# A change to a kernel

A Trainium2 kernel in raw Bass. Each change is traced through the code before it is run; then its result is given, and at the end why.

## The inputs

From the reference program:

~~~python
D_MODEL = 2048
BATCH = 1
SEQ = 256
DEPTH = 1
N_MEM = 256
NORM_EPS = 1e-6
SSD_WIDTH = D_MODEL // 2
SSD_HEAD_DIM = 64
SSD_HEADS = SSD_WIDTH // SSD_HEAD_DIM
SSD_GROUPS = 2
SSD_HEADS_PER_GROUP = SSD_HEADS // SSD_GROUPS
SSD_STATE = 128
SSD_CONV = 4
SSD_CHUNK = 128
SSD_CONV_DIM = SSD_WIDTH + 2 * SSD_GROUPS * SSD_STATE
SSD_IN = SSD_WIDTH + SSD_CONV_DIM + SSD_HEADS
RWKV_WIDTH = D_MODEL - SSD_WIDTH
RWKV_HEAD_DIM = 64
RWKV_HEADS = RWKV_WIDTH // RWKV_HEAD_DIM
RWKV_DECAY_RANK = 96
RWKV_AAA_RANK = 96
RWKV_GATE_RANK = 256
RWKV_IN = 3 * RWKV_WIDTH + RWKV_DECAY_RANK + RWKV_AAA_RANK + RWKV_GATE_RANK
RWKV_LN_EPS = 64e-5
MIX_WIDTH = SSD_WIDTH + RWKV_WIDTH
D_IN = SSD_IN + RWKV_IN
XATTN_HEADS = 4
XATTN_HEAD_DIM = D_MODEL // XATTN_HEADS
D_FF = 4 * D_MODEL
GRID_W = 64
CTX_LEN = 256
D_MIX = D_MODEL
HEAD_DIM = 128
NA_WIDTH = D_MIX // 2
NA_HEADS = NA_WIDTH // HEAD_DIM
NA_KH = 8
NA_KW = 16
FN_WIDTH = D_MIX // 4
FN_GROUPS = 4
HY_ORDER = 2
HY_BANDS = 16
def setup_inputs(seed=0):
    out = dict(first_inputs(seed))
    for name, value in second_inputs(seed + 1).items():
        if name != "x":
            out[name + "_2"] = value
    return out
def setup_inputs(seed=0):
    import zlib
    import numpy as np
    out = dict(_drawn_inputs(seed))
    spreads = {}
    factors = {'norm_mix_g': 2.709,
     'ssd_conv_b': 6.753,
     'ssd_norm_g': 4.999,
     'rwkv_w2': 7.308,
     'rwkv_a0': 4.184,
     'rwkv_k_k': 4.581,
     'rwkv_k_a': 3.123,
     'rwkv_ln_w': 8.0,
     'rwkv_ln_b': 8.0,
     'norm_x_g': 8.0,
     'norm_mem_g': 8.0,
     'norm_ffn_g': 3.398,
     'final_norm_g': 2.852,
     'norm1_g_2': 8.0,
     'norm2_g_2': 21.844,
     'na_rpb_2': 64.0,
     'hy_conv_b_2': 40.078,
     'hy_b1_2': 7.274,
     'hy_b2_2': 8.0,
     'hy_freq_2': 8.0,
     'hy_bias_2': 8.0,
     'mix_norm_g_2': 35.392,
     'ffn_conv_b_2': 24.304,
     'final_norm_g_2': 20.679}
    for name, (base, spread) in spreads.items():
        noise = np.random.default_rng([zlib.crc32(name.encode()), seed]).standard_normal(out[name].shape)
        drawn = base * np.exp(spread * noise) if base else spread * noise
        out[name] = jnp.asarray(drawn.astype(out[name].dtype))
    for name, factor in factors.items():
        out[name] = (out[name] * factor).astype(out[name].dtype)
    return out
~~~

## The kernel

This version passes the check below. Parts that the changes do not touch are left out, as marked.

~~~python
from contextlib import ExitStack
from itertools import accumulate, islice
import concourse.bass as bass
from concourse import mybir
F32 = mybir.dt.float32
F32R = mybir.dt.float32r
ACT = mybir.ActivationFunctionType
ALU = mybir.AluOpType
AX_X = mybir.AxisListType.X
ADD, SUB, MUL, MAX, MIN = ALU.add, ALU.subtract, ALU.mult, ALU.max, ALU.min
P = 128
T = 256
# ... lines 13 to 25 stand in the diff
CN = 512
# ... lines 27 to 37 left out
    out, at = {}, 0
# ... lines 39 to 42 left out
class Count:
    def __init__(self, sem, by):
        self.sem, self.by, self.n, self.points, self.total = sem, by, 0, {}, 0
    def up(self, *points):
        self.n += self.by
        for point in points:
            self.points[point] = self.n
        return self.sem, self.by
    def at(self, *point):
        return self.sem, self.points.get(point[0] if len(point) == 1 else point, self.by)
    def now(self):
        return self.sem, self.n
    def end(self):
        return self.sem, max(self.total, self.by)
    def restart(self):
        self.total, self.n = self.n, 0
class Stage:
    def __init__(self, count, name):
        self.p, self.v, self.a, self.g = (count(f"{name}_{x}") for x in ("pe", "dve", "act", "pool"))
    def ended(self, e):
        if self.p.total:
            e.wait_ge(*self.p.end())
        if self.v.total:
            e.wait_ge(*self.v.end())
        if self.a.total:
            e.wait_ge(*self.a.end())
        if self.g.total:
            e.wait_ge(*self.g.end())
# ... lines 71 to 75 left out
class Side:
# ... lines 77 to 89 left out
    def beside(self, product, every=1.0):
        for weight in product:
            self.due = min(self.due, 0.0) + every * (1.0 if weight is None else weight)
            while self.due > 0 and self.parts:
                self.due -= self.step()
# ... lines 95 to 97 left out
    def rest(self):
        while self.parts:
            self.step()
def alternate(*parts):
    live = list(parts)
    while live:
        for part in list(live):
            got = next(part, "over")
# ... lines 106 to 114 stand in the diff
def part(steps, n):
    for _ in range(n):
        yield next(steps)
def weave(main, extra, per):
    n = 0
    for weight in main:
        yield weight
        n += 1
        if n % per == 0:
            for other in islice(extra, 2):
                yield other
# ... lines 126 to 134 left out
def build(nc, A_, out):
    top = ExitStack()
    with top:
        counts = []
        def count(name, by=1):
            counts.append(Count(top.enter_context(nc.semaphore("s_" + name)), by))
            return counts[-1]
        def landing(name):
            return count(name, 16)
        def scope(side="left"):
            st = ExitStack()
            return st, lambda name, shape, dt=F32: st.enter_context(nc.sbuf_tensor(name, shape, dt, side=side))
        base, new = scope()
        PSUM = top.enter_context(nc.psum_tensor("psum", [P, 8, 512], F32))
# ... lines 149 to 153 left out
        MT = new("mats", [P, len(MATS) * P])
# ... lines 155 to 158 left out
        ident, ones, bones = (MT[:, i * P:(i + 1) * P] for i in range(3))
        s1, new = scope()
        HX = new("h1", [P, 16, 2 * T], F32R)
        HH, HL = HX[:, :, 0:T], HX[:, :, T:2 * T]
        sm, new = scope()
        M1 = new("m1", [P, len(MATS1) * P + 2 * T])
        m1 = {n: M1[:, i * P:(i + 1) * P] for i, n in enumerate(MATS1)}
        rm128 = M1[:, len(MATS1) * P:len(MATS1) * P + T]
        RS2 = rm128
        rm64 = M1[:, len(MATS1) * P + T:len(MATS1) * P + 2 * T]
# ... lines 169 to 179 stand in the diff
        FW1 = new("hw1", [33, 64])
# ... lines 181 to 196 stand in the diff
        DTT = new("dtt", [P, 2, 16])
# ... lines 198 to 210 left out
        sx, new = scope()
        MX = new("mem0", [P, 16, T])
        TM2 = new("tm2", [P, 8, T])
        sx.close()
        sx, new = scope()
# ... lines 216 to 233 left out
        xt, new = scope("right")
        XT = new("xt", [P, 16, T])
        r0, new = scope("right")
        GX = new("g", [P, 16, 2 * T], F32R)
        GH, GL = GX[:, :, 0:T], GX[:, :, T:2 * T]
        s4, new = scope()
        TM = new("tm4", [P, 8, T])
        ACC = new("acc4", [P, T])
        AC2 = new("acc4b", [P, T])
# ... lines 243 to 248 stand in the diff
        QT = new("qt", [P, 16, T])
        PT = TM[:, 4:8, :].rearrange("p (a m) t -> p a m t", a=2)
        s5.close()
        r1, new = scope("right")
        CH = new("chi", [P, 16, T], F32R)
        CL = new("clo", [P, 16, T], F32R)
        s5, new = scope()
# ... lines 256 to 261 left out
        s6, new = scope()
# ... lines 263 to 266 left out
        s6c, new = scope()
# ... lines 268 to 270 left out
        s7, new = scope()
# ... lines 272 to 278 left out
        s8, new = scope()
# ... lines 280 to 286 left out
        s9, new = scope()
# ... lines 288 to 295 left out
        s4, new = scope()
# ... lines 297 to 304 left out
        GP = new("gp", [P, 4, T + 2])
# ... lines 306 to 310 left out
        def col(name, j=0, rows=P):
            return PK[0:rows, off[name] + j:off[name] + j + 1]
        def cols_of(name, j, n):
            return PK[:, off[name] + j:off[name] + j + n]
        w_in = [landing(f"chunk{i}") for i in range(NR)]
        hi, lo, mm = count("hi"), count("lo"), count("mm")
        ev_a, ev_v = count("evac_act"), count("evac_dve")
        ada = Stage(count, "ada")
# ... lines 319 to 325 stand in the diff
        d_bi = [landing("bi0"), landing("bi1")]
        fills = count("fills")
# ... lines 328 to 331 left out
        def plan(name, w, k0, kt, spans, by, together=1):
# ... lines 333 to 347 left out
        def cols(a, b, step=CN):
            return [(c, min(step, b - c)) for c in range(a, b, step)]
        def plan_ada(name, a, b):
            PL[name] = []
            for n in range(a, b):
                PL[name].append((n, []))
                for k in range(0, 16, 2):
                    PL[name][-1][1].append(chunk("ada_w_2", 0, k, 2, 512 * n, 512))
                    plain.add(len(chunks) - 1)
                    yield
        def made(steps):
# ... lines 359 to 377 stand in the diff
        made(plan("q2", "w_in_2", 0, 16, cols(0, 1024), "a"))
        made(plan("fh", "w_in_2", 0, 16, cols(3072, 5120), "a"))
        made(plan_ada("ada4", NA3, NA4))
# ... lines 381 to 404 left out
        def tile_of(g, q):
            return PSUM[:, 2 * (g % 2) + q // 2, (q % 2) * T:(q % 2) * T + T]
# ... lines 407 to 430 left out
        def stream(e, split, ahead, blocks, evac=None, post=None, carry=None, per=1, last=None):
# ... lines 432 to 449 left out
        def gemm_p(e, blocks, pairs, need, starts=None, carry=None):
# ... lines 451 to 479 left out
        def gemm_wide_p(e, blocks, X, need, carry=None):
# ... lines 481 to 508 left out
        def gemm_tok_p(e, blocks, lhs, need):
            for bi, (g, c0, n, ids) in enumerate(blocks):
                for i, k0, m in ids:
# ... lines 512 to 517 left out
                    for r, (XH, XL, sl) in enumerate(lhs):
                        o = tok_tile(g, r, n)
                        for kk in range(m):
                            k = k0 + kk
                            last = i == ids[-1][0] and kk == m - 1
# ... lines 523 to 544 left out
                        evac(e, g, r, bi, n, "blk" if r == nr - 1 else "part")
# ... lines 546 to 551 stand in the diff
            e.activation(sf[:, 1, 0:16], cols_of("c_ctx", 0, 16), ACT.Silu).then_inc(*ada.a.up("sf"))
        def ada_first_v(e):
# ... lines 554 to 560 stand in the diff
                for j in range(4):
                    x = e.matmul(PSUM[:, ada_bank(n), 2 * j:2 * j + 2], mo[:, 128 * j:128 * j + 128], CB[:, :], start=True, stop=True)
                x.then_inc(*ada.p.up(("mod", n)))
            for n, ids in PL[name]:
                for ci, (i, k0, m) in enumerate(ids):
                    if n == 0 and ci == 0:
                        e.wait_ge(*ada.g.at("sf"))
# ... lines 568 to 584 left out
        def ada_a(e, name, mo, hi_to, weight=None):
# ... lines 586 to 597 left out
        def ada_v(e, name, lo_to, weight=None):
            def modulation(n):
                e.wait_ge(*ada.p.at("mod", n))
                e.tensor_tensor(MOD[:, 4 * n:4 * n + 4, :], PSUM[:, ada_bank(n), 0:8].rearrange("p (n c) -> p n c", c=2),
                                bc(cols_of("ada_b", 4 * n, 4), 2, [P, 4, 2]), ADD).then_inc(*ada.v.up(("mod", n)))
            for n, ids in PL[name]:
                for ci, (i, k0, m) in enumerate(ids):
                    lo_to(e, reach(i, 2))
                    if ci == 6 and n > PL[name][0][0]:
                        modulation(n - 1)
                    yield weight
            modulation(PL[name][-1][0])
        def ada_g(e, name, weight=None):
            for _, ids in PL[name]:
                for _ in ids:
                    yield weight
        def norm_a(e, s, src, tmp, rs, n_eps, H, gain=None, shift=None, need=None):
# ... lines 615 to 650 left out
                e.tensor_tensor(tmp[:, 0:4, :], tmp[:, 0:4, :], tmp[:, 4:8, :], ADD).then_inc(*s.g.up(("sum", g)))
# ... lines 652 to 659 left out
        def norm_p(e, s, tmp, need=None):
# ... lines 661 to 677 left out
        def norm_v(e, s, src, tmp, rs, H, L, gain, shift, free=None, gains=None):
# ... lines 679 to 691 left out
        def normed_v(e, s, src, tmp, rs, H, L, gain, shift):
# ... lines 693 to 696 left out
            for g in range(4):
# ... lines 698 to 709 left out
                    yield
# ... lines 711 to 754 stand in the diff
                x = e.activation(HH[:, j, :], MX[:, j, :], ACT.Copy, scale=col("norm_mem_g", j))
            x.then_inc(*mem.a.up(("hi", g)))
        def mem_low(e, g):
            e.wait_ge(*mem.a.at("hi", g))
# ... lines 759 to 783 stand in the diff
            d = [HD[:, i, :] for i in range(3)]
            yield
            for layer, (wt, rhs) in enumerate(((FW1, ZT[:, :]), (FW2, d[2]))):
                if layer == 0:
                    e.wait_ge(*d_h1.at("all"))
                    e.wait_ge(*fn.a.at("rt"))
# ... lines 790 to 817 left out
        def spectrum_v(e):
# ... lines 819 to 848 left out
        def spectrum_a(e):
# ... lines 850 to 859 left out
            for o in range(2):
                yield
                for ri in range(2):
                    for f in range(2):
                        e.wait_ge(*spt.p.at("spec", o, ri, f))
# ... lines 865 to 886 stand in the diff
                if n > 1:
                    e.wait_ge(*ssd.a.at("xs", n - 2))
                e.tensor_scalar(b, XB[:, j, 3:T + 3], col("conv_w", 36 + j), None, MUL).then_inc(*ssd.v.up())
                for i in (2, 1, 0):
                    e.wait_ge(*ssd.v.now())
                    e.scalar_tensor_tensor(b, XB[:, j, i:i + T], col("conv_w", 12 * i + j), b, MUL, ADD).then_inc(*ssd.v.up(("conv", n)))
# ... lines 893 to 958 left out
            for b in range(4, 8):
                e.wait_ge(*ssd.p.at("yt", b))
                for j in (2 * b - 8, 2 * b - 7):
                    x = e.scalar_tensor_tensor(YS[:, j, :], XB[:, j, 3:T + 3], col("ssd_d", j),
                                               PSUM[:, b, (j % 2) * T:(j % 2) * T + T], MUL, ADD)
# ... lines 964 to 969 stand in the diff
                e.wait_ge(*ssd.a.at("rg", g))
                e.reciprocal(RGS[:, g, :], RGS[:, g, :]).then_inc(*ssd.v.up())
# ... lines 972 to 976 left out
        def ssd_a(e):
# ... lines 978 to 1018 left out
            for g in range(2):
                e.wait_ge(*ssd.v.at("gated"))
                e.activation(ZZ[:, 4 * g:4 * g + 4, :], YS[:, 4 * g:4 * g + 4, :], ACT.Square).then_inc(*ssd.a.up(("zsq", g)))
                yield
# ... lines 1023 to 1028 stand in the diff
            d = [DT[0:16, i, :] for i in range(4)]
# ... lines 1030 to 1113 left out
        def U(j):
            return RK[:, row(j), 1:T + 1]
# ... lines 1116 to 1140 left out
        def load_w2(e, hf):
            c = slice(512 * hf, 512 * hf + 512)
            e.dma_start(BT[0:96, 0, :], A_["rw2"][:, c]).then_inc(*d_w2.up())
            e.dma_start(KT[0:96, 0, :], A_["ra2"][:, c]).then_inc(*d_w2.up(("half", hf)))
        def mixing_g(e):
# ... lines 1146 to 1152 stand in the diff
        def half_g(e, hf):
# ... lines 1154 to 1216 left out
        def mixing_v(e, a, b):
            if a == 0:
                e.tensor_scalar(OK[:, :], cols_of("k_a", 0, 8), -1.0, 1.0, MUL, ADD).then_inc(*rw.v.up("ok"))
            for n in range(a, b):
                e.wait_ge(*rw.g.at("shift", n))
                for j in (2 * n, 2 * n + 1):
                    x = e.scalar_tensor_tensor(U(j), RING[n % 3][:, j % 2, :], col("mu", j), U(j), MUL, ADD)
                x.then_inc(*rw.v.up(("mix", n)))
                yield
# ... lines 1226 to 1250 left out
            e.tensor_tensor(RT[:, :, :], RT[:, :, :], rr, MUL).then_inc(*rw.v.up(("rt", hf)))
# ... lines 1252 to 1632 left out
            e.tensor_tensor(HL[:, 4 * g:4 * g + 4, :], mixed_of(g), HH[:, 4 * g:4 * g + 4, :].bitcast(F32), SUB).then_inc(*mx.v.up(("lo", g)))
        def add_v(e, name, g, q, t, what, scale=None):
            e.wait_ge(*mm.at("tile", g, q))
            for n, half in enumerate((second_of(g, q), first_of(g, q))):
                if n:
                    e.wait_ge(*ev_v.now())
                if scale is None:
                    x = e.tensor_tensor(XT[:, t, :], half, XT[:, t, :], ADD)
                else:
                    x = e.scalar_tensor_tensor(XT[:, t, :], half, scale(t), XT[:, t, :], MUL, ADD)
                x.then_inc(*(ev_v.up((what, g), ("x", name, t)) if n else ev_v.up()))
        def squares_a(e, name, t, acc, sq, key, gain=None):
# ... lines 1645 to 1664 left out
        def factor_p(e, name, acc, bank=4, key="acc"):
            e.wait_ge(*res.g.at(key, name, 15))
            e.matmul(PSUM[:, bank, 0:T], ones, acc, start=True, stop=True).then_inc(*res.p.up(("ss", key, name)))
# ... lines 1668 to 1756 left out
        def up_evac_v(e, i, g, q, t, what):
            r = RB[:, t % 4, :]
            e.wait_ge(*ev_a.at("up", i, t))
            e.tensor_tensor(r, first_of(g, q), r, ADD).then_inc(*ev_v.up((what, g)))
            if i == 0 and t == 0:
                e.wait_ge(*res.v.at("rs", "xo"))
            e.wait_ge(*ev_v.now())
            e.scalar_tensor_tensor(r, r, 0.0, RS[:, 0, :], MAX, MUL).then_inc(*ev_v.up(("up", i, t)))
        def up_evac_a(e, i, g, q, t, what):
            e.wait_ge(*mm.at("tile", g, q))
            if i == 0 and t == 0:
                xat.ended(e)
            if t > 3:
                e.wait_ge(*ff1.v.at("lo", i, t - 4))
            elif i:
                e.wait_ge(*ff1.v.at("lo", i - 1, 12 + t))
            e.activation(RB[:, t % 4, :], second_of(g, q), ACT.Copy).then_inc(*ev_a.up(("up", i, t)))
        def up_post_a(e, i, t):
            r = RB[:, t % 4, :]
            if t == 0:
                product_done(e, f"dn{i - 1}" if i else "xo")
            e.wait_ge(*ev_v.at("up", i, t))
            e.activation(r, r, ACT.Square).then_inc(*ff1.a.up())
            e.wait_ge(*ff1.a.now())
            e.activation(HH[:, t, :], r, ACT.Copy).then_inc(*ff1.a.up(("hi", i, t)))
        def up_post_v(e, i, t):
            e.wait_ge(*ff1.a.at("hi", i, t))
            e.tensor_tensor(HL[:, t, :], RB[:, t % 4, :], HH[:, t, :].bitcast(F32), SUB).then_inc(*ff1.v.up(("lo", i, t)))
        def both_squares_a(e, t):
            squares_a(e, "dn3", t, ACC[:, :], SQ2, "acc")
            squares_a(e, "dn3", t, AC2[:, :], TM, "acc2", lambda t: col("final_g", t))
# ... lines 1788 to 1873 left out
            e.tensor_tensor(BI[:, h % 2, :, :], BI[:, h % 2, :, :], MS[:, :, :], ADD).then_inc(*nat.g.up(("bias", h)))
# ... lines 1875 to 2032 left out
                e.tensor_tensor(GL[:, k:k + 4, :], Y2[:, k:k + 4, :], GH[:, k:k + 4, :].bitcast(F32), SUB).then_inc(*mgd.v.up(("lo", k)))
# ... lines 2034 to 2160 left out
            e.tensor_tensor(u, first_of(g, q), u, ADD).then_inc(*ev_v.up((what, g), ("gate", gt)))
# ... lines 2162 to 2209 left out
            e.tensor_tensor(FL[:, t, :], UB[:, t % 4, :], FH[:, t, :].bitcast(F32), SUB).then_inc(*ff2.v.up(("lo", gt)))
        def sync(e):
            e.dma_start(PK[:, :], A_["pack"]).then_inc(*d_pk.up("all"))
            e.dma_start(MT[:, :], A_["mats"]).then_inc(*d_mt.up("all"))
            for i in range(len(chunks)):
# ... lines 2215 to 2217 left out
                elif j >= 0:
                    e.wait_ge(*lo.at(j))
                e.dma_start(view(WRAW[i % NR], i), chunks[i][0]).then_inc(*w_in[i % NR].up())
            for j in range(3, 16, 4):
                e.wait_ge(*sn.v.at("final", j))
                e.dma_start(out[:, j - 3:j + 1, :], XT[:, j - 3:j + 1, :]).then_inc(*d_out.up())
# ... lines 2224 to 2238 stand in the diff
            side = Side(half_p(e, 0), half_p(e, 1))
            extra = ada_p(e, "ada1", MO0[:, :], WA)
            side.beside(weave(gemm_p(e, PL["xk"], [(HH, HL)], lambda e, k: e.wait_ge(*mem.v.at("lo", k // 4))), extra, WK), RW)
# ... lines 2242 to 2248 stand in the diff
            e.wait_ge(*rw.a.end())
            made(product)
            side = Side()
            e.wait_ge(*rw.v.end())
            for b in range(4):
                side.beside(gemm_wide_p(e, PL["xq"][2 * b:2 * b + 2], GX, lambda e, k: None if b else e.wait_ge(*res.v.at("lo", "out", k)),
                                        (lambda e, ci: ci == 3 and factor_p(e, "out", ACC[:, :])) if b == 0 else None), 1.4)
                side.parts.append(xhead_p(e, b))
            side.beside(gemm_wide_p(e, PL["xo"][0:2], HX, lambda e, k: e.wait_ge(*xat.v.at("o", 4 * (k // 4) + 3))), 2.0)
            side.rest()
# ... lines 2259 to 2268 stand in the diff
            side.beside(ada_p(e, "ada3", MO1))
            side.rest()
            e.wait_ge(*inn.v.at("lo", 3))
            e.wait_ge(*ctx.v.at("lo", 3))
            e.wait_ge(*ada.v.at("mod", NA3 - 1))
# ... lines 2274 to 2284 left out
            def rest():
                yield from merged_p(e, 0, 8, 1024)
                yield from fourier_p(e)
                yield from merged_p(e, 8, 12, 512)
# ... lines 2289 to 2303 left out
            for i in range(4):
# ... lines 2305 to 2308 left out
                for _ in gemm_wide_p(e, PL[f"dd{i}"], FX, lambda e, k: e.wait_ge(*ff2.v.at("lo", 11 * i + k))):
                    pass
            factor_p(e, "dd3", ACA[:, :])
# ... lines 2312 to 2326 stand in the diff
            mem.ended(e)
            side = Side(half_v(e, 0), half_v(e, 1))
            extra = ada_v(e, "ada1", lo_to, WA)
# ... lines 2330 to 2359 left out
            def xo_carry(e, ci):
                if ci < 2:
                    operand_v(e, "xo", 14 + ci, "norm_ffn_g")
                if ci == 3:
# ... lines 2364 to 2374 stand in the diff
            side.rest()
            for _ in stream(e, lo_to, 2, PL["k2"]):
                pass
# ... lines 2378 to 2385 left out
            def rest():
                yield from merged_v(e, 0, 8, 1024)
                yield from idle(8)
                yield from merged_v(e, 8, 12, 512)
# ... lines 2390 to 2414 left out
            e.wait_ge(*res.v.now())
# ... lines 2416 to 2418 left out
                    x.then_inc(*sn.v.up(("final", j)))
# ... lines 2420 to 2437 stand in the diff
            mem.ended(e)
            side = Side(half_a(e, 0), half_a(e, 1))
            extra = ada_a(e, "ada1", MO0[:, :], hi_to, WA)
# ... lines 2441 to 2467 left out
            def xo_carry(e, ci):
                if ci < 2:
                    next_a(e, "xo", 14 + ci, "norm_ffn_g")
                if ci == 3:
# ... lines 2472 to 2481 stand in the diff
            ff1.ended(e)
            side = Side(inner_a(e))
            side.beside(ada_a(e, "ada3", MO1, hi_to))
# ... lines 2485 to 2497 left out
            def rest():
                yield from merged_a(e, 0, 8, 1024)
                yield from fourier_a(e)
                yield from merged_a(e, 8, 12, 512)
# ... lines 2502 to 2529 left out
                squares_a(e, "dd3", t, ACA[:, :], SQA, "acc")
# ... lines 2531 to 2541 stand in the diff
            e.memset(RK[:, :, 0:1], 0.0).then_inc(*fills.up("zpad"))
            e.dma_start(M1[:, :], A_["mats1"]).then_inc(*d_m1.up("all"))
# ... lines 2544 to 2558 stand in the diff
            e.dma_start(VX[:, :, :], VXD).then_inc(*d_kx.up("all"))
# ... lines 2560 to 2615 left out
    def cols(v, n=None):
        v = np.asarray(v).reshape(-1)
        return np.ascontiguousarray(v.reshape(-1, 128).T)
# ... lines 2619 to 2629 left out
        "norm_mix_g": cols(a["norm_mix_g"]), "conv_w": tiles(a["ssd_conv_w"][0, :, 0]), "conv_b": cols(a["ssd_conv_b"]),
# ... lines 2631 to 2649 left out
    m1 = [c >= r, level(r, c, 1)] + [level(c, r, s) for s in (1, 2, 4, 8, 16, 32)] + [same & (r < c), same & (r <= c)]
# ... lines 2651 to 2677 left out
    lo, hi = np.log(1e-2) / 1.5, np.log(1e-2) / 0.3
# ... lines 2679 to 2710 left out
~~~

## The check

Each version is built for the chip and then run in the instruction-level simulator with its race detector on. The run must end, and the outputs must be finite and agree with the reference within bounds. A version can fail by a data race, a semaphore race, a deadlock, NaN or inf, wrong values, a read of memory that it has not written, or a refusal by the build. The simulator fills memory that was never written with NaN and refuses most reads of bytes that still belong to an earlier tile. The race detector takes semaphore waits and drains, with what follows from them, as order. Queue order serves between TensorE's matmuls and transposes, except in the row-tile case below; on another engine it does not order a compute instruction's write after an earlier compute instruction's read, whatever the distance. It also counts as data races, when nothing orders them, two engines on one PSUM bank and 32-partition quadrant, reads included; two matmuls from different row tiles of one tiling mode into one bank and quadrant; and two Pool instructions in which different Q7 cores both read or both write the same 16 partitions, the cores being counted from each operand's start partition. A wait on an engine's compute instruction covers its earlier compute instructions. Most reads of SBUF or PSUM bytes last written under another tensor's name are refused, padding included.

## Change 1, to the kernel above

~~~diff
--- before.py
+++ after.py
@@ -13,13 +13,14 @@
 NR = 6
 NH = 4
 CS = 1024
-NA0 = 6
+NA0 = 8
 WK = 2
-WV = 4
+WV = 2
+WF = 4
+RSPEC = 0.5
 WA = 0.15
 RW = 0.92
 ROUT = 1.5
-NA1 = 9
 NA2 = 12
 NA3 = 15
 NA4 = 22
@@ -106,9 +107,9 @@
             if got == "over":
                 live.remove(part)
             yield None if got == "over" else got
-def idle(n):
+def idle(n, weight=None):
     for _ in range(n):
-        yield
+        yield weight
 def then(what, e):
     what(e)
     yield
@@ -169,11 +170,17 @@
         YS = new("ys", [P, 8, T])
         RC2 = new("rc2", [P, 4])
         MO0 = new("mo_0", [P, CN])
+        sb, new = scope()
+        ZZ = new("zz", [P, 8, T])
+        XB = new("xb", [P, 12, T + 3])
+        DT = new("dt", [16, 4, T])
+        RS1 = new("rs1", [P, T])
         sx, new = scope()
         X0 = new("x0", [P, 16, T])
         TM1 = new("tm1", [P, 8, T])
-        RS1 = new("rs1", [P, T])
+        sx.close()
         sp, new = scope()
+        HF = new("hf", [P, 2, 2048])
         SPEC0 = new("spec", [P, 2, 2, 2, 512])
         DF0 = new("dft0", [P, 2, 2, T])
         ZT = new("zt", [33, T])
@@ -181,16 +188,10 @@
         FW2 = new("hw2", [64, 64])
         FW3 = new("hw3", [64, 2048])
         WN = new("win", [P, 2, 2, 512])
-        HF = new("hf", [P, 2, 2048])
         HD = new("hd", [64, 3, T])
         sp.close()
-        sx.close()
         rk, new = scope("right")
         RK = new("rk", [P, 28, T + 1])
-        sb, new = scope()
-        ZZ = new("zz", [P, 8, T])
-        XB = new("xb", [P, 12, T + 3])
-        DT = new("dt", [16, 4, T])
         sc, new = scope()
         AC = new("cacc", [P, 2, T])
         SEL = new("sel", [16, 16 * P])
@@ -243,6 +244,7 @@
         SQ2 = new("sq4", [P, 2, T])
         RS = new("rs4", [P, 2, T])
         SMX = new("sm4", [P, 8, 4])
+        MO4 = TM[:, 2:4, :].rearrange("p a t -> p (a t)")
         s5, new = scope()
         KX = new("kx", [P, 16, T])
         VX = new("vx", [P, 2, 2048])
@@ -319,7 +321,8 @@
         fn, spt, ssd, mem, rw, mx = (Stage(count, n) for n in ("fnorm", "spec", "ssd", "mem", "rwkv", "mix"))
         res, xat, ctx, ff1, sn = (Stage(count, n) for n in ("res", "xattn", "ctx", "ffn1", "norm2"))
         inn, nat, hyn, fou, mgd, ff2 = (Stage(count, n) for n in ("inner", "na", "hyena", "fourier", "merged", "ffn2"))
-        d_pk, d_mt, d_x0, d_m1, d_sel = (landing(n) for n in ("pk", "mt", "x0", "m1", "sel"))
+        d_pk, d_mt, d_m1, d_sel = (landing(n) for n in ("pk", "mt", "m1", "sel"))
+        d_x0 = [landing(f"x0_{g}") for g in range(4)]
         d_h1, d_h3, d_df0, d_spec, d_mem, d_w2, d_g2 = (landing(n) for n in ("h1", "h3", "df0", "spec", "mem", "w2", "g2"))
         d_stg = [landing(f"stg{i}") for i in range(4)]
         d_xt, d_kx, d_cx, d_ms, d_df, d_fc, d_sp, d_out = (landing(n) for n in ("xt", "kx", "cx", "ms", "df", "fc", "sp", "out"))
@@ -359,19 +362,19 @@
             for _ in steps:
                 pass
         PL = {}
-        made(plan_ada("ada0", 0, NA0))
-        made(plan("in_ssd", "w_in", 0, 16, cols(0, 2560) + [(2560, 128)], "a"))
-        made(plan("in_rwkv", "w_in", 0, 16, cols(2576, 5648, 256) + [(5648, 224), (5840, 256)], "a"))
-        woven = plan_ada("ada1", NA0, NA2)
+        made(plan("in_ssd", "w_in", 0, 16, cols(0, 2560) + [(2560, 128)], "v"))
+        made(plan("in_rwkv", "w_in", 0, 16, cols(2576, 5648, 256) + [(5648, 224), (5840, 256)], "v"))
+        woven = plan_ada("ada1", 0, NA0)
         made(weave(plan("xk", "xattn_wk", 0, 16, cols(0, 2048, 256), "v"), woven, WK))
         made(weave(plan("xv", "xattn_wv", 0, 16, cols(0, 2048, 256), "a"), woven, WV))
         made(woven)
         made(plan("out", "w_out", 0, 16, cols(0, 2048, 256), "v", 2))
         made(plan("xq", "xattn_wq", 0, 16, cols(0, 2048, 256), "v"))
         made(plan("xo", "xattn_wo", 0, 16, cols(0, 2048, 256), "v", 2))
+        woven = plan_ada("ada2", NA0, NA2)
         for i in range(4):
-            made(plan(f"up{i}", "ffn_w1", 0, 16, cols(2048 * i, 2048 * i + 2048, 256), "v"))
-            made(plan(f"dn{i}", "ffn_w2", 16 * i, 16, cols(0, 2048, 256), "v"))
+            made(weave(plan(f"up{i}", "ffn_w1", 0, 16, cols(2048 * i, 2048 * i + 2048, 256), "v"), woven if i == 2 else iter(()), WF))
+            made(weave(plan(f"dn{i}", "ffn_w2", 16 * i, 16, cols(0, 2048, 256), "v"), woven if i == 2 else iter(()), WF))
         made(plan_ada("ada3", NA2, NA3))
         made(plan("k2", "w_in_2", 0, 16, cols(1024, 2048, 256), "a"))
         made(plan("v2", "w_in_2", 0, 16, cols(2048, 3072, 256), "a"))
@@ -546,6 +549,8 @@
         def ada_first_g(e):
             e.memset(SF[:, 16:31, :], 0.0).then_inc(*ada.g.up("sf"))
         def ada_first_a(e):
+            for g in range(4):
+                e.dma_start(X0[:, 4 * g:4 * g + 4, :], A_["x"][:, 4 * g:4 * g + 4, :]).then_inc(*d_x0[g].up("all"))
             sf = SF[:, :, :].rearrange("p k m -> p m k")
             e.wait_ge(*d_pk.at("all"))
             e.activation(sf[:, 0, 0:16], cols_of("c", 0, 16), ACT.Silu)
@@ -554,7 +559,7 @@
             e.wait_ge(*d_mt.at("all"))
             e.reduce_max(CB[:, :], ident.rearrange("p (c r) -> p r c", r=32)[:, 0:2, :], AX_X).then_inc(*ada.v.up("comb"))
         def ada_bank(n):
-            return (1 if NA0 <= n < NA2 else 0) + 2 * (n % 2)
+            return 1 + 2 * (n % 2) if n < NA0 else 6 + n % 2 if n < NA2 else 2 * (n % 2)
         def ada_p(e, name, mo, weight=None):
             def gather(n):
                 e.wait_ge(*ada.a.at("mo", n))
@@ -711,44 +716,58 @@
                 yield
             low(3)
             yield
-        def mem_a(e):
-            e.wait_ge(*d_mem.at("all"))
-            e.activation(TM2[:, 0:4, :], MX[:, 0:4, :], ACT.Square).then_inc(*mem.a.up(("sq", 0)))
-            yield
+        def sums_a(e, s, src, tmp, rs, rc=None, weight=None):
+            e.activation(tmp[:, 0:4, :], src[:, 0:4, :], ACT.Square).then_inc(*s.a.up(("sq", 0)))
+            yield weight
             for g in range(1, 4):
                 if g > 1:
-                    e.wait_ge(*mem.g.at("sum", g - 1))
-                e.activation(TM2[:, 4:8, :], MX[:, 4 * g:4 * g + 4, :], ACT.Square).then_inc(*mem.a.up(("sq", g)))
-                yield
-                yield
-            e.wait_ge(*mem.p.at("ss"))
-            e.activation(RS2, PSUM[:, 4, 0:T], ACT.Sqrt, bias=col("eps6"), scale=1.0 / 2048)
-            e.activation(RC2[:, :], PSUM[:, 5, 0:4], ACT.Sqrt, bias=col("eps6"), scale=1.0 / 2048).then_inc(*mem.a.up("rt"))
-            yield
-        def mem_g(e):
+                    e.wait_ge(*s.g.at("sum", g - 1))
+                e.activation(tmp[:, 4:8, :], src[:, 4 * g:4 * g + 4, :], ACT.Square).then_inc(*s.a.up(("sq", g)))
+                yield weight
+                yield weight
+            e.wait_ge(*s.p.at("ss"))
+            x = e.activation(rs, PSUM[:, 4, 0:T], ACT.Sqrt, bias=col("eps6"), scale=1.0 / 2048)
+            if rc is not None:
+                x = e.activation(rc, PSUM[:, 5, 0:4], ACT.Sqrt, bias=col("eps6"), scale=1.0 / 2048)
+            x.then_inc(*s.a.up("rt"))
+            yield weight
+        def sums_g(e, s, tmp):
             for g in range(1, 4):
-                e.wait_ge(*mem.a.at("sq", g))
+                e.wait_ge(*s.a.at("sq", g))
                 if g > 1:
-                    e.wait_ge(*mem.g.now())
-                e.tensor_tensor(TM2[:, 0:4, :], TM2[:, 0:4, :], TM2[:, 4:8, :], ADD).then_inc(*mem.g.up(("sum", g)))
-        def mem_p(e):
-            yield from idle(7)
-            e.wait_ge(*ssd.a.end())
-            e.wait_ge(*ssd.v.end())
-            e.wait_ge(*mem.g.at("sum", 3))
+                    e.wait_ge(*s.g.now())
+                e.tensor_tensor(tmp[:, 0:4, :], tmp[:, 0:4, :], tmp[:, 4:8, :], ADD).then_inc(*s.g.up(("sum", g)))
+        def sums_p(e, s, tmp, column=False, weight=None):
+            yield from idle(7, weight)
+            e.wait_ge(*s.g.at("sum", 3))
             for i in range(4):
-                e.matmul(PSUM[:, 4, 0:T], ones, TM2[:, i, :], start=i == 0, stop=i == 3)
-            for r in range(2):
-                for i in range(4):
-                    x = e.matmul(PSUM[:, 5, 2 * r:2 * r + 2], TM2[:, i, 128 * r:128 * r + 128], ones[:, 0:2], start=i == 0, stop=i == 3)
-            x.then_inc(*mem.p.up("ss"))
-            yield
-        def mem_v(e):
-            yield from idle(7)
-            e.wait_ge(*mem.a.at("rt"))
-            e.reciprocal(RS2, RS2)
-            e.reciprocal(RC2[:, :], RC2[:, :]).then_inc(*mem.v.up("rs"))
-            yield
+                x = e.matmul(PSUM[:, 4, 0:T], ones, tmp[:, i, :], start=i == 0, stop=i == 3)
+            if column:
+                for r in range(2):
+                    for i in range(4):
+                        x = e.matmul(PSUM[:, 5, 2 * r:2 * r + 2], tmp[:, i, 128 * r:128 * r + 128], ones[:, 0:2], start=i == 0, stop=i == 3)
+            x.then_inc(*s.p.up("ss"))
+            yield weight
+        def sums_v(e, s, rs, rc=None, weight=None):
+            yield from idle(7, weight)
+            e.wait_ge(*s.a.at("rt"))
+            x = e.reciprocal(rs, rs)
+            if rc is not None:
+                x = e.reciprocal(rc, rc)
+            x.then_inc(*s.v.up("rs"))
+            yield weight
+        def x_high(e, g):
+            e.wait_ge(*d_x0[g].at("all"))
+            for j in range(4 * g, 4 * g + 4):
+                x = e.activation(HH[:, j, :], X0[:, j, :], ACT.Copy, scale=col("norm_mix_g", j))
+            x.then_inc(*fn.a.up(("hi", g)))
+        def x_low(e, g):
+            e.wait_ge(*fn.a.at("hi", g))
+            for j in range(4 * g, 4 * g + 4):
+                x = e.scalar_tensor_tensor(HL[:, j, :], X0[:, j, :], col("norm_mix_g", j), HH[:, j, :].bitcast(F32), MUL, SUB)
+            x.then_inc(*fn.v.up(("lo", g)))
+        def mem_landed(e):
+            e.wait_ge(*d_mem.at("all"))
         def mem_high(e, g):
             e.wait_ge(*mm.at("chunk", PL["in_rwkv"][-1][3][g][0]))
             for j in range(4 * g, 4 * g + 4):
@@ -759,25 +778,18 @@
             for j in range(4 * g, 4 * g + 4):
                 x = e.scalar_tensor_tensor(HL[:, j, :], MX[:, j, :], col("norm_mem_g", j), HH[:, j, :].bitcast(F32), MUL, SUB)
             x.then_inc(*mem.v.up(("lo", g)))
-        def spectrum_g(e):
+        def load_filters(e):
             e.dma_start(ZT[:, :], A_["zt"]).then_inc(*d_h1.up())
             e.dma_start(FW1[:, :], A_["hy_w1"]).then_inc(*d_h1.up())
             e.dma_start(FW2[:, :], A_["hy_w2"]).then_inc(*d_h1.up("all"))
             e.dma_start(FW3[:, :], A_["hy_w3"]).then_inc(*d_h3.up())
             e.dma_start(WN[:, :, :, :].rearrange("p a b t -> p (a b t)"), A_["win"]).then_inc(*d_h3.up("all"))
             e.dma_start(DF0[:, :, :, :].rearrange("p a b t -> p (a b t)"), A_["dft"][:, 0:1024]).then_inc(*d_df0.up("all"))
-            yield
-            yield
-            yield
-            for n in range(4):
-                yield
+        def spectrum_g(e):
             for o in range(2):
                 f_, b_ = HF[:, :, 1024 * o:1024 * o + 512], HF[:, :, 1024 * o + 512:1024 * o + 1024]
                 e.wait_ge(*spt.v.at("hf", 3))
                 e.tensor_tensor(f_, f_, b_, ADD).then_inc(*spt.g.up(("even", o)))
-                yield
-                yield
-                yield
             e.wait_ge(*spt.a.at("spec", 1, 1))
             e.dma_start(SPD, SPEC0[:, :, :, :, :].rearrange("p a b c n -> p (a b c n)")).then_inc(*d_spec.up("all"))
         def spectrum_p(e):
@@ -865,22 +877,30 @@
                         x = e.activation(SPEC0[:, o, ri, f, :], PSUM[:, 4 + 2 * ri + f, :], ACT.Copy)
                     x.then_inc(*spt.a.up(("spec", o, ri)))
                     yield
-        def ssd_evac_a(e, g, q, t, what):
+        def ssd_evac_v(e, g, q, t, what):
             e.wait_ge(*mm.at("tile", g, q))
+            if t == 0:
+                e.wait_ge(*fn.v.at("rs"))
             ps = tile_of(g, q)
             if t < 8:
-                x = e.activation(ZZ[:, t, :], ps, ACT.Silu)
+                x = e.tensor_tensor(ZZ[:, t, :], ps, RS1[:, :], MUL)
             elif t < 20:
-                x = e.activation(XB[:, t - 8, 3:T + 3], ps, ACT.Copy)
+                x = e.tensor_tensor(XB[:, t - 8, 3:T + 3], ps, RS1[:, :], MUL)
             else:
-                x = e.activation(DT[:, 0, :], ps[0:16, :], ACT.Copy)
-            x.then_inc(*ev_a.up((what, g), ("ssd", t)))
-        def rwkv_evac_a(e, g, q, t, what):
+                x = e.tensor_tensor(DT[:, 0, :], ps[0:16, :], RS1[0:16, :], MUL)
+            x.then_inc(*ev_v.up((what, g), ("ssd", t)))
+        def gate_a(e, t):
+            if t < 8:
+                e.wait_ge(*ev_v.at("ssd", t))
+                e.activation(ZZ[:, t, :], ZZ[:, t, :], ACT.Silu).then_inc(*ssd.a.up(("gate", t)))
+        def rwkv_evac_v(e, g, q, t, what):
             e.wait_ge(*mm.at("tile", g, q))
-            e.activation(U(t), tile_of(g, q), ACT.Copy).then_inc(*ev_a.up((what, g), ("rwkv", t)))
+            if t == 0:
+                e.wait_ge(*fills.at("zpad"))
+            e.tensor_tensor(U(t), tile_of(g, q), RS1[:, :], MUL).then_inc(*ev_v.up((what, g), ("rwkv", t)))
         CONV = [8, 9, 10, 11] + list(range(8))
         def ssd_v(e):
-            e.wait_ge(*ev_a.at("ssd", 20))
+            e.wait_ge(*ev_v.at("ssd", 20))
             e.wait_ge(*fills.at("xpad"))
             for n, j in enumerate(CONV):
                 b = AC[:, j % 2, :]
@@ -964,6 +984,7 @@
                 x.then_inc(*ssd.v.up(("ys", b)))
             yield
             e.wait_ge(*ssd.v.now())
+            e.wait_ge(*ssd.a.at("gate", 7))
             e.tensor_tensor(YS[:, :, :], YS[:, :, :], ZZ[:, :, :], MUL).then_inc(*ssd.v.up("gated"))
             for g in range(2):
                 yield
@@ -1023,6 +1044,9 @@
                 e.wait_ge(*ssd.p.at("ss", g))
                 e.activation(RGS[:, g, :], PSUM[:, 4 + g, 0:T], ACT.Sqrt, bias=col("eps6"), scale=1.0 / 512).then_inc(*ssd.a.up(("rg", g)))
                 yield
+        def psum_of_ssd_read(e):
+            e.wait_ge(*ssd.a.end())
+            e.wait_ge(*ssd.v.end())
         def ssd_p(e):
             for n in range(12):
                 yield
@@ -1146,7 +1170,7 @@
             e.tensor_tensor(M1C[:, 1:10, 0:64], M1C[:, 1:10, 0:64], M1C[:, 1:10, 64:128], ADD).then_inc(*rw.g.up())
             e.tensor_tensor(M1C[:, 0, 0:64], ident[:, 0:64], ident[:, 64:128], ADD).then_inc(*rw.g.up("masks"))
             for n in range(14):
-                e.wait_ge(*ev_a.at("rwkv", 2 * n + 1))
+                e.wait_ge(*ev_v.at("rwkv", 2 * n + 1))
                 if n > 2:
                     e.wait_ge(*rw.v.at("mix", n - 3))
                 e.tensor_tensor(RING[n % 3], RK[:, row(2 * n):row(2 * n) + 2, 0:T], UU(2 * n, 2 * n + 2), SUB).then_inc(*rw.g.up(("shift", n)))
@@ -2224,15 +2248,11 @@
             e.wait_ge(*d_out.end())
         def tensor(e):
             e.wait_ge(*d_mt.at("all"))
-            side = Side(idle(5), norm_p(e, fn, TM1), spectrum_p(e))
-            side.beside(ada_p(e, "ada0", MO0[:, :]))
+            side = Side(sums_p(e, fn, TM1, False, 0.3), spectrum_p(e))
+            side.beside(gemm_p(e, PL["in_ssd"], [(HH, HL)], lambda e, k: e.wait_ge(*fn.v.at("lo", k // 4))), RSPEC)
             side.rest()
-            first = lambda e, k: e.wait_ge(*fn.v.at("lo", k // 4))
-            e.wait_ge(*ada.v.at("mod", NA0 - 1))
-            for _ in gemm_p(e, PL["in_ssd"], [(HH, HL)], first):
-                pass
             e.wait_ge(*spt.a.end())
-            side = Side(ssd_p(e), idle(1), mem_p(e), idle(12))
+            side = Side(ssd_p(e), then(psum_of_ssd_read, e), sums_p(e, mem, TM2, True), idle(12))
             side.beside(gemm_p(e, PL["in_rwkv"], [(HH, HL)], lambda e, k: None, lambda n: [0, 96] if n == 224 else [0, 128]), 1.25)
             side.rest()
             e.wait_ge(*mem.a.end())
@@ -2242,7 +2262,7 @@
             side.beside(weave(gemm_tok_p(e, PL["xv"], [(HH, HL, slice(0, 128)), (HH, HL, slice(128, 256))], lambda e, k: None),
                               extra, WV), RW)
             made(extra)
-            e.wait_ge(*ada.v.at("mod", NA2 - 1))
+            e.wait_ge(*ada.v.at("mod", NA0 - 1))
             product = gemm_wide_p(e, PL["out"], HX, lambda e, k: e.wait_ge(*mx.v.at("lo", k // 4)))
             side.beside(part(product, 6), ROUT)
             side.rest()
@@ -2259,10 +2279,17 @@
             for _ in gemm_wide_p(e, PL["xo"][2:], HX, lambda e, k: None):
                 pass
             side = Side(idle(6), norm_p(e, ctx, TM, lambda e: e.wait_ge(*res.a.at("rt", "xo"))))
+            extra = ada_p(e, "ada2", MO4, WA)
             for i in range(4):
-                side.beside(gemm_wide_p(e, PL[f"up{i}"], GX, lambda e, k: None if i else e.wait_ge(*res.v.at("lo", "xo", k)),
-                                        (lambda e, ci: ci == 3 and factor_p(e, "xo", ACC[:, :])) if i == 0 else None))
-                side.beside(gemm_wide_p(e, PL[f"dn{i}"], HX, lambda e, k: e.wait_ge(*ff1.v.at("lo", i, k))))
+                if i == 2:
+                    xat.ended(e)
+                side.beside(weave(gemm_wide_p(e, PL[f"up{i}"], GX, lambda e, k: None if i else e.wait_ge(*res.v.at("lo", "xo", k)),
+                                              (lambda e, ci: ci == 3 and factor_p(e, "xo", ACC[:, :])) if i == 0 else None),
+                                  extra if i == 2 else iter(()), WF))
+                side.beside(weave(gemm_wide_p(e, PL[f"dn{i}"], HX, lambda e, k: e.wait_ge(*ff1.v.at("lo", i, k))),
+                                  extra if i == 2 else iter(()), WF))
+                if i == 2:
+                    made(extra)
             side.rest()
             side = Side(inner_p(e))
             last_ends(e, "dn3")
@@ -2312,15 +2339,15 @@
         def vector(e):
             ada_first_v(e)
             lo_to = Ahead(split_lo)
-            side = Side(idle(5), norm_v(e, fn, X0, TM1, RS1[:, :], HH, HL, lambda j: col("norm_mix_g", j), None), spectrum_v(e))
-            side.beside(ada_v(e, "ada0", lo_to))
+            for g in range(2):
+                lo_to(e, g)
+                x_low(e, g)
+            side = Side(sums_v(e, fn, RS1[:, :], None, 0.3), then(fn.ended, e), spectrum_v(e))
+            side.beside(stream(e, lo_to, 2, PL["in_ssd"], ssd_evac_v, None, lambda e, ci: ci < 2 and x_low(e, 2 + ci)), RSPEC)
             side.rest()
-            for _ in stream(e, lo_to, 2, PL["in_ssd"]):
-                pass
-            fn.ended(e)
             spt.ended(e)
-            side = Side(ssd_v(e), then(ssd.ended, e), mem_v(e), mixing_v(e, 0, 12))
-            side.beside(stream(e, lo_to, 2, PL["in_rwkv"], last=lambda e, ci: ci and mem_low(e, ci - 1)), 1.25)
+            side = Side(ssd_v(e), then(ssd.ended, e), sums_v(e, mem, RS2, RC2[:, :]), mixing_v(e, 0, 12))
+            side.beside(stream(e, lo_to, 2, PL["in_rwkv"], rwkv_evac_v, last=lambda e, ci: ci and mem_low(e, ci - 1)), 1.25)
             mem_low(e, 3)
             side.rest()
             made(mixing_v(e, 12, 14))
@@ -2364,11 +2391,16 @@
                     factor_v(e, "xo", RS[:, 0, :])
             side = Side(idle(6), norm_v(e, ctx, CX, TM, RS[:, 1, :], CH, CL, lambda j: GS[:, 0, j:j + 1],
                                         lambda j: MOD[:, j, 1:2], None, ctx_gains_v))
+            extra = ada_v(e, "ada2", lo_to, WA)
             for i in range(4):
-                side.beside(stream(e, lo_to, 2, PL[f"up{i}"], lambda e, g, q, t, what: up_evac_v(e, i, g, q, t, what),
-                                   lambda e, t: up_post_v(e, i, t), xo_carry if i == 0 else None))
-                side.beside(stream(e, lo_to, 2, PL[f"dn{i}"], lambda e, g, q, t, what: add_v(e, f"dn{i}", g, q, t, what), None,
-                                   lambda e, ci: ci < 2 and up_post_v(e, i, 14 + ci)))
+                side.beside(weave(stream(e, lo_to, 2, PL[f"up{i}"], lambda e, g, q, t, what: up_evac_v(e, i, g, q, t, what),
+                                         lambda e, t: up_post_v(e, i, t), xo_carry if i == 0 else None),
+                                  extra if i == 2 else iter(()), WF))
+                side.beside(weave(stream(e, lo_to, 2, PL[f"dn{i}"], lambda e, g, q, t, what: add_v(e, f"dn{i}", g, q, t, what), None,
+                                         lambda e, ci: ci < 2 and up_post_v(e, i, 14 + ci)),
+                                  extra if i == 2 else iter(()), WF))
+                if i == 2:
+                    made(extra)
             side.rest()
             side = Side(inner_v(e))
             side.beside(ada_v(e, "ada3", lo_to))
@@ -2420,18 +2452,16 @@
         def scalar(e):
             ada_first_a(e)
             hi_to = Ahead(split_hi)
-            side = Side(idle(5), norm_a(e, fn, X0, TM1, RS1[:, :], "eps6", HH, None, None, lambda e: e.wait_ge(*d_x0.at("all"))),
-                        spectrum_a(e))
-            side.beside(ada_a(e, "ada0", MO0[:, :], hi_to))
+            for g in range(4):
+                hi_to(e, min(g, 2))
+                x_high(e, g)
+            side = Side(sums_a(e, fn, X0, TM1, RS1[:, :], None, 0.3), then(fn.ended, e), spectrum_a(e))
+            side.beside(stream(e, hi_to, 3, PL["in_ssd"], None, gate_a), RSPEC)
             side.rest()
-            fn.ended(e)
             spt.ended(e)
             e.wait_ge(*d_spec.at("all"))
-            for _ in stream(e, hi_to, 3, PL["in_ssd"], ssd_evac_a):
-                pass
-            side = Side(ssd_a(e), then(ssd.ended, e), mem_a(e), idle(12))
-            e.wait_ge(*fills.at("zpad"))
-            side.beside(stream(e, hi_to, 3, PL["in_rwkv"], rwkv_evac_a, last=lambda e, ci: ci and mem_high(e, ci - 1)), 1.25)
+            side = Side(ssd_a(e), then(ssd.ended, e), then(mem_landed, e), sums_a(e, mem, MX, TM2, RS2, RC2[:, :]), idle(12))
+            side.beside(stream(e, hi_to, 3, PL["in_rwkv"], None, last=lambda e, ci: ci and mem_high(e, ci - 1)), 1.25)
             mem_high(e, 3)
             side.rest()
             mixing_a(e)
@@ -2472,10 +2502,19 @@
                     factor_a(e, "xo", RS[:, 0, :])
             side = Side(idle(6), norm_a(e, ctx, CX, TM, RS[:, 1, :], "eps6", CH, lambda j: GS[:, 0, j:j + 1],
                                         lambda j: MOD[:, j, 1:2], lambda e: e.wait_ge(*d_cx.at("all"))))
+            extra = ada_a(e, "ada2", MO4, hi_to, WA)
             for i in range(4):
-                side.beside(stream(e, hi_to, 3, PL[f"up{i}"], lambda e, g, q, t, what: up_evac_a(e, i, g, q, t, what), lambda e, t: up_post_a(e, i, t), xo_carry if i == 0 else None))
-                side.beside(stream(e, hi_to, 3, PL[f"dn{i}"], None, (lambda e, t: both_squares_a(e, t)) if i == 3 else None,
-                                   lambda e, ci: ci < 2 and up_post_a(e, i, 14 + ci)))
+                if i == 2:
+                    side.rest()
+                    ctx.ended(e)
+                side.beside(weave(stream(e, hi_to, 3, PL[f"up{i}"], lambda e, g, q, t, what: up_evac_a(e, i, g, q, t, what),
+                                         lambda e, t: up_post_a(e, i, t), xo_carry if i == 0 else None),
+                                  extra if i == 2 else iter(()), WF))
+                side.beside(weave(stream(e, hi_to, 3, PL[f"dn{i}"], None, (lambda e, t: both_squares_a(e, t)) if i == 3 else None,
+                                         lambda e, ci: ci < 2 and up_post_a(e, i, 14 + ci)),
+                                  extra if i == 2 else iter(()), WF))
+                if i == 2:
+                    made(extra)
             side.rest()
             for t in range(14, 16):
                 both_squares_a(e, t)
@@ -2531,11 +2570,10 @@
             factor_a(e, "dd3", RSA[:, 0, :])
         def gpsimd(e):
             ada_first_g(e)
-            e.dma_start(X0[:, :, :], A_["x"]).then_inc(*d_x0.up("all"))
-            side = Side(idle(5), norm_g(e, fn, TM1), spectrum_g(e))
-            side.beside(ada_g(e, "ada0"))
-            side.rest()
+            load_filters(e)
+            sums_g(e, fn, TM1)
             fn.ended(e)
+            spectrum_g(e)
             spt.ended(e)
             e.wait_ge(*d_spec.at("all"))
             e.memset(XB[:, :, 0:3], 0.0).then_inc(*fills.up("xpad"))
@@ -2544,15 +2582,16 @@
             e.dma_start(SEL[:, :], A_["sel"]).then_inc(*d_sel.up("all"))
             ssd.ended(e)
             e.dma_start(MX[:, :, :], A_["mem"]).then_inc(*d_mem.up("all"))
-            mem_g(e)
+            sums_g(e, mem, TM2)
             mixing_g(e)
             mem.ended(e)
+            e.wait_ge(*ev_v.at("rwkv", 27))
             load_w2(e, 0)
             side = Side(half_g(e, 0), half_g(e, 1))
             side.rest()
             rw.ended(e)
             mx.ended(e)
-            e.wait_ge(*ada.p.at("mod", NA2 - 1))
+            e.wait_ge(*ada.p.at("mod", NA0 - 1))
             for landed_all in d_stg:
                 e.wait_ge(*landed_all.at("all"))
             e.dma_start(KX[:, :, :], KXD).then_inc(*d_kx.up())
~~~

### Trace

1. The hunks, in order.
 - Constants: NA0 6→8, WV 4→2, new WF=4 and RSPEC=0.5, NA1 dropped; `idle` takes a weight.
 - Left SBUF stack: ZZ, XB, DT, RS1 now lie below X0/TM1; `sx` closes before `sp`; HF comes first in `sp`.
 - MO4 = TM[:, 2:4].
 - d_x0 becomes four semaphores.
 - Plans: ada0 is gone, ada1 is n 0..7, ada2 is n 8..11 woven into up2/dn2; in_ssd and in_rwkv go from "a" to "v".
 - X0 loads move to the scalar queue; `ada_bank` is remapped.
 - mem_* becomes sums_*, with x_high and x_low added; the filter loads move first on gpsimd.
 - Evacuations move to vector and multiply by RS1; gate_a does Silu in place on ZZ.
 - psum_of_ssd_read is added, and the shift waits on ev_v.
 - Engine bodies are regrouped; gpsimd gains a wait on ("rwkv", 27).

2. Does the new stack let live tensors overlap? ZZ is 8192 bytes, XB 12432, DT 4096 and RS1 1024, so 25744 in `sb`. From its top X0 takes 0..16384 and TM1 16384..24576. In `sp`, HF takes 0..16384, SPEC0 16384..32768, and DF0 starts at 32768, with ZT, FW1, FW2, FW3, WN and HD above. `load_filters` writes only DF0 and higher, so its early DMAs miss X0 and TM1. The in_ssd evacuations write `sb`, which nothing in `sp` covers.

3. Who frees X0 before HF, and TM1 before SPEC0? Vector has `then(fn.ended, e)` ahead of `spectrum_v`, and scalar has it ahead of `spectrum_a`. Stage fn covers x_high and the squares (fn.a), x_low (fn.v), the ones matmul (fn.p) and the sums (fn.g). Gpsimd calls `fn.ended(e)` before `spectrum_g`. All readers of the old bytes are waited for.

4. Can vector's wait on its own stage stand before its own increments? Carries run x_low(2) and x_low(3) at ci 0 and 1. With 0.5 credit per chunk and 0.3 per sums step, credit runs 0.5, 0.2, −0.1; 0.4, 0.1, −0.2; 0.3, just above 0, about −0.3; 0.2, −0.1. The eighth sums step (rs) falls at the fifth yield, after both lows. `fn.ended` follows rs, so every fn.v increment precedes it.

5. The sums chain itself. sums_a: sq 0 at step 1, sq 1..3 over the next six steps, Sqrt at step 8. sums_p has seven idles, then the matmuls; sums_v has seven idles, then the reciprocal. Gpsimd adds group 1 after sq 1, which covers sq 0; sq 2 rewrites tmp[4:8] only after sum 1. Step 8 comes at the fifth yield on all three engines, when chunks 0..4 are issued. X0 is read by Square only after x_high waited on all four d_x0. No cycle appears here.

6. RS1 as an operand. `ssd_evac_v` at t == 0 waits on fn.v "rs"; the first 512-wide block has 8 chunks, later than the fifth. One input is PSUM and one SBUF, legal on VectorE: the Trainium skill's PSUM page limits it to one PSUM tensor input. The 16-row DT slice matches RS1[0:16]. Arithmetic: (x·g)W scaled per token by rs equals the normed product, and all consumers come after evacuation.

7. Silu in place: gate_a waits on ev_v ("ssd", t), then increments "gate"; the multiply into YS waits on ssd.a ("gate", 7). zsq overwrites ZZ only after "gated". XB 0:3 is filled by gpsimd, disjoint from 3:T+3, and ssd_v waits on xpad.

8. Does anything else still wait on ev_a for ssd or rwkv? The printed waits in ssd_v and mixing_g are changed. The first part of ssd_a and most of ssd_p, where DT is consumed, are left out; a stale ev_a wait there would never be met before xv. No printed line has one.

9. mixing_v now shares a queue with the evacuation that its shift needs. in_rwkv has 14 blocks of 4 chunks, 56 yields, 70 steps at 1.25. Mixing step n is about S+10+n, where S is ssd_v's yield count; n = 11 needs block 11 evacuated, roughly yield 48 to 52, so S of about 39 to 44. ssd_v's count is left out. n = 12 and 13 come after the stream. The old order already needed vector's splits ahead of the same shift, so the bound tightens by only a few yields. It stays open but narrow.

10. Pacing of the spectrum: vector and scalar have one more step (`fn.ended`) than PE, so PE leads by about two chunks. If PE waits there on scalar's matching step, scalar must split further. With three ahead and NH = 4 that could need a matmul not yet issued. Whether spectrum_p waits in the same step depends on omitted lines. Its first step is a bare `yield`, which gives slack.

11. PSUM banks: in_ssd takes 0..3 and the printed spectrum reads take 4..7. sums_p uses bank 4, and spectrum_p waits on fn.a "rt". ada1 n 0..7 uses banks 1 and 3, while 256-wide blocks use q 0..1, so banks 0 and 2. ada2 uses 6 and 7; PE waits `xat.ended` first. mem's sums use 4 and 5, after `psum_of_ssd_read`.

12. Chunk counts: ada1 is 64 chunks; xk 32/2·2 = 32 and xv the same, total 64. ada2 is 32; up2 32/4·2 = 16 and dn2 16. Plans and streams weave with the same constants, and `made(extra)` runs the last modulation.

13. MO4: scalar does `side.rest()` and `ctx.ended(e)` at i == 2, so ctx's use of TM is over. The 128 yields before that exceed the ctx norm's few steps on vector and PE, so the wait is met. SQ2 has two slots; if the second squares use TM alike, they are TM[:, 0:2], but that body is left out. They start in dn3 anyway, after ada2. MOD columns for n < 8 are waited for by PE; n 8..11 come later.

14. RS1's end of life: MX and TM2 need 24576 bytes; if they start where `sb` did, RS1 at about 24720 lies above them. Vector still reads RS1 up to rwkv tile 27; gpsimd waits on that before load_w2. RK's zero column is waited for at t == 0. The homes of RING and M1C are left out.

15. Weighing: every printed reuse of memory and bank is closed. The riskiest new access is HF over X0, closed by `then(fn.ended, e)`. What remains is a possible deadlock from pacing (steps 9 and 10), then a stale wait in omitted lines; neither follows from a printed line. The forecast is a pass.

Verdict before the run: it passes the check (chance of passing: 64 in 100).

### Result

The version passed the check.

## Why change 1 passed

A near version failed with a semaphore race:

~~~text
SemaphoreRace: Activation (I-30041) waits for semaphore $185 s_x0 >= 16, which can be met by Activation (I-30031) (incremented it to 16) and also by Activation (I-30034) (incremented it to 64): on hardware the wait may pass after either.
~~~

From that version to this one (the hunks that bear on the fault; 9 others are left out):

~~~diff
--- before.py
+++ after.py
@@ -322,5 +322,6 @@
         res, xat, ctx, ff1, sn = (Stage(count, n) for n in ("res", "xattn", "ctx", "ffn1", "norm2"))
         inn, nat, hyn, fou, mgd, ff2 = (Stage(count, n) for n in ("inner", "na", "hyena", "fourier", "merged", "ffn2"))
-        d_pk, d_mt, d_x0, d_m1, d_sel = (landing(n) for n in ("pk", "mt", "x0", "m1", "sel"))
+        d_pk, d_mt, d_m1, d_sel = (landing(n) for n in ("pk", "mt", "m1", "sel"))
+        d_x0 = [landing(f"x0_{g}") for g in range(4)]
         d_h1, d_h3, d_df0, d_spec, d_mem, d_w2, d_g2 = (landing(n) for n in ("h1", "h3", "df0", "spec", "mem", "w2", "g2"))
         d_stg = [landing(f"stg{i}") for i in range(4)]
@@ -550,5 +551,5 @@
         def ada_first_a(e):
             for g in range(4):
-                e.dma_start(X0[:, 4 * g:4 * g + 4, :], A_["x"][:, 4 * g:4 * g + 4, :]).then_inc(*d_x0.up(("x", g)))
+                e.dma_start(X0[:, 4 * g:4 * g + 4, :], A_["x"][:, 4 * g:4 * g + 4, :]).then_inc(*d_x0[g].up("all"))
             sf = SF[:, :, :].rearrange("p k m -> p m k")
             e.wait_ge(*d_pk.at("all"))
@@ -755,7 +756,7 @@
                 x = e.reciprocal(rc, rc)
             x.then_inc(*s.v.up("rs"))
-            yield
+            yield weight
         def x_high(e, g):
-            e.wait_ge(*d_x0.at("x", g))
+            e.wait_ge(*d_x0[g].at("all"))
             for j in range(4 * g, 4 * g + 4):
                 x = e.activation(HH[:, j, :], X0[:, j, :], ACT.Copy, scale=col("norm_mix_g", j))
~~~

The easiest place to break was the split of x into four loads. `ada_first_a` starts four DMAs back to back on the scalar queue, and `x_high(e, g)` consumes group g as soon as it lands.

The near version put all four on one semaphore, `d_x0.up(("x", g))`, with thresholds 16, 32, 48 and 64. The message says the wait `s_x0 >= 16` can be met by I-30031, which brings it to 16, and also by I-30034, which brings it to 64. I-30031 is likely the group 0 load, I-30034 the group 3 load and I-30041 the wait in `x_high(e, 0)`.

The deciding rule is on a skill page: a DMA's increment of 16 arrives as separate counts from engines that finish independently, so with two DMAs in flight on one semaphore, the later one's early counts can fill the earlier one's threshold. The message reports the same ambiguity, and page and message agree.

This version has `d_x0 = [landing(f"x0_{g}") for g in range(4)]`, increments `d_x0[g].up("all")` and waits on `d_x0[g].at("all")`. Each semaphore has one load, so 16 can only mean that this group landed.

The older kernel loaded X0 with one DMA, which left nothing to confuse. That the near version would read stale x on a chip is not run.

The trace in hindsight. The forecast was right. Step 5 comes nearest: "X0 is read by Square only after x_high waited on all four d_x0". It uses those waits without asking whether a later load could satisfy one. Step 1 lists the four semaphores but no step tests them, and step 15 names HF over X0 as the riskiest access instead. 

The result settles, for the simulator, the doubts of steps 8, 9 and 10: no stale evacuation wait hung the run, and the pacing did not deadlock. Those three rested on left-out parts of `ssd_a`, `ssd_p`, `ssd_v` and the spectrum code; step 4 on where the left-out `stream` calls its carry; step 13 on a guess about `squares_a`; step 14 on unseen homes of RING and M1C.

To carry over. When one load is split into several DMAs in flight together and consumed piece by piece, check that each piece has its own semaphore, because rising thresholds on a shared one do not identify which DMA landed.
